# Two-layer diffusion transformer block with three mixers and gated feed-forward

A Trainium2 kernel in Tile, and a series of changes to it. Each change is traced through the code, then its result is given.

The kernel keeps four residual tiles `R` in SBUF and runs two layers: the first on all four token tiles, the second with queries on tiles 2 and 3 only. Matrix products split each weight slab in `wload` into `hi` and `lo` parts, and each `mm3` call adds three TensorE matmuls for one `kk` of a slab into PSUM banks of tag `mm`, which are then evacuated. The modulation values come from `ada_group`, a generator that `ada_step` advances between weight slabs and `ada_flush` runs to its end; its results stand in the dictionaries `adaC` and `ggd`. The mixer heads are generators too, stepped in turn by `lockstep`. Tile orders readers after writers, and each tag's slots are handed on once all accessors of the earlier tile are done.

## The inputs

The reference program's inputs, by name, type and shape:

~~~text
x: float32 [1, 256, 1024]
c: float32 [1, 1024]
ctx: float32 [1, 256, 1024]
c_ctx: float32 [1024]
w_ada: float32 [2, 1024, 6144]
b_ada: float32 [2, 6144]
g_pre_mix: float32 [2, 1024]
g_post_mix: float32 [2, 1024]
g_pre_ffn: float32 [2, 1024]
g_post_ffn: float32 [2, 1024]
w_in: float32 [2, 1024, 4752]
b_in: float32 [2, 4752]
w_out: float32 [2, 1024, 1024]
ml_f_bias: float32 [2, 8]
ml_norm: float32 [2, 384]
hg_lb: float32 [2, 1024]
hg_norm: float32 [2, 256]
da_lambda: float32 [2, 4, 48]
da_norm: float32 [2, 96]
w_ffn_gate: float32 [2, 1024, 2816]
w_ffn_up: float32 [2, 1024, 2816]
w_ffn_down: float32 [2, 2816, 1024]
~~~

## The kernel

This version passes the check below. Parts that the changes do not touch are left out, as marked.

~~~python
import math
from contextlib import ExitStack
import numpy as np
import concourse.bass as bass
import concourse.tile as tile
from concourse import mybir
from concourse.masks import make_identity
from concourse._compat import with_exitstack
F32 = mybir.dt.float32
F32R = mybir.dt.float32r
U8 = mybir.dt.uint8
BF16 = mybir.dt.bfloat16
AF = mybir.ActivationFunctionType
ALU = mybir.AluOpType
AX = mybir.AxisListType
P = 128
D = 1024
KD = D // P
DEPTH = 2
EPS = 1e-6
NEG = -1e30
FLOOR = 1e-30
DFF = 2816
ML_H, ML_D = 4, 96
HG_H, HG_V = 4, 64
DA_H, DA_D, DA_V = 4, 48, 96
GRID_W = 64
O_MLQ, O_MLV, O_MLO, O_MLI = 0, 768, 1152, 1536
O_HGQ, O_HGF, O_HGV = 1552, 2064, 3088
O_DAQ, O_DAV = 3600, 4368
C_U, C_L, C_J, C_COS, C_SIN, C_N = 0, 128, 256, 384, 432, 480
LEVELS = (1, 2, 4, 8, 16, 32, 64)
def const_table():
    c = np.zeros((P, C_N), np.float32)
    j, t = np.arange(P)[:, None], np.arange(P)[None, :]
    c[:, C_U:C_U + P] = j <= t
    c[:, C_L:C_L + P] = j >= t
# ... lines 38 to 40 left out
    col = np.tile(np.arange(GRID_W), n // GRID_W).astype(np.float32)
    half = DA_D // 2
    inv = (np.float32(10000.0) ** (-np.arange(0, half, 2, dtype=np.float32) / np.float32(half))).astype(np.float32)
    ang = np.concatenate([row[:, None] * inv, col[:, None] * inv], axis=1).astype(np.float32)
    for i in range(2):
        c[:, C_COS + 24 * i:C_COS + 24 * i + 24] = np.cos(ang[i * P:(i + 1) * P])
        c[:, C_SIN + 24 * i:C_SIN + 24 * i + 24] = np.sin(ang[i * P:(i + 1) * P])
    return c
def mask_table():
    s, t = np.arange(P)[:, None], np.arange(P)[None, :]
    m = np.zeros((P, len(LEVELS), P), np.float32)
    for i, lv in enumerate(LEVELS):
        same = (s // (2 * lv)) == (t // (2 * lv))
        m[:, i, :] = same & ((s // lv) != (t // lv))
    return m.reshape(P, -1)
def vap(base, off, dims):
    return bass.AP(tensor=base.tensor, offset=base.offset + off,
                   ap=[list(base.ap[0])] + [list(d) for d in dims])
DUMP = None
AHEAD = 2000
def lockstep(*gens):
    gens = list(gens)
    while gens:
        for g in list(gens):
            try:
                next(g)
            except StopIteration:
                gens.remove(g)
@with_exitstack
def dit_block(ctx: ExitStack, tc: tile.TileContext, x, c, ctx_in, c_ctx, w_ada, b_ada, g_pre_mix,
# ... lines 71 to 73 left out
    V, S, G, PE, SY = nc.vector, nc.scalar, nc.gpsimd, nc.tensor, nc.sync
    def dump(name, ap):
        if DUMP is not None and name in DUMP:
            SY.dma_start(out=DUMP[name], in_=ap)
    pool = lambda name, bufs=1, **kw: ctx.enter_context(tc.tile_pool(name=name, bufs=bufs, **kw))
# ... lines 79 to 82 left out
    yp = pool("yp")
    wp = pool("wp")
    sm = pool("sm", 2)
    psm = pool("psm", 4, space=bass.MemoryType.PSUM)
# ... lines 87 to 90 left out
    def nm(s):
        uid[0] += 1
        return f"{s}_{uid[0]}"
    def pst(shape, mm=False):
        if mm:
            return psm.tile(shape, F32, tag="mm", name=nm("mm"))
        return psx.tile(shape, F32, tag="mx", name=nm("mx"))
    rows = const.tile([P, P], F32, tag="rows", name="rows")
# ... lines 99 to 101 left out
    def add_rows(key, src, eng):
        n = src.shape[0]
        pos[key] = nrow[0]
        eng.dma_start(out=rows[nrow[0]:nrow[0] + n, :], in_=src)
        nrow[0] += n
# ... lines 107 to 109 left out
    ident = const.tile([P, P], F32, tag="ident", name="ident")
# ... lines 111 to 113 left out
    cc = const.tile([P, 16], F32, tag="cc", name="cc")
    V.tensor_copy(cc, prow[:, 0:16])
    sig = const.tile([P, 16], F32, tag="sig", name="sig")
    S.activation(sig, cc, AF.Sigmoid)
    csil = const.tile([P, KD, 32], F32, tag="csil", name="csil")
    V.memset(csil, 0.0)
    for r in range(2):
        V.tensor_mul(csil[:, :, r], cc[:, 8 * r:8 * r + 8], sig[:, 8 * r:8 * r + 8])
    adaC, ggd = {}, {}
    def ada_group(l, g, early=None):
        ba = par.tile([P, 512], F32, tag="ba", name=nm("ba"))
        G.memset(ba, 0.0)
        for r in range(2):
            G.dma_start(out=ba[r::32, :], in_=b_ada[l, g * 2048:(g + 1) * 2048].rearrange("(j n) -> j n", j=4))
        ps = psa.tile([P, 512], F32, tag="ada", name=nm("ada"))
        for k in range(KD):
            raws = []
            for hf in range(2):
                if early is None:
                    raw = wp.tile([P, 1024], F32, tag="araw", name=nm("araw"), bufs=2)
                else:
                    raw = early.tile([P, 1024], F32, tag=f"e{k}{hf}", name=nm("araw"))
                SY.dma_start(out=raw, in_=w_ada[l, k * P:(k + 1) * P, g * 2048 + hf * 1024:g * 2048 + (hf + 1) * 1024])
                raws.append(raw)
            for j in range(4):
                PE.matmul(ps[32 * j:32 * j + 32, :], lhsT=csil[:, k, :],
                          rhs=raws[j // 2][:, (j % 2) * 512:(j % 2 + 1) * 512],
                          start=k == 0, stop=k == KD - 1, skip_group_check=True)
            if k < KD - 1:
                yield
        V.tensor_add(ba, ps, ba)
        pt = pst([P, 4, P])
        for c_ in range(4):
            PE.transpose(pt[:, c_, :], ba[:, c_ * P:(c_ + 1) * P], ident)
        cm = par.tile([P, 4, 4, 2], F32, tag=f"adaC{g}", name=nm("adaC"), bufs=2)
        V.tensor_copy(cm, vap(pt, 0, [[P, 4], [32, 4], [1, 2]]))
        adaC[l, g] = cm
        if g > 0:
            gp = par.tile([P, 512], F32, tag="gp", name=nm("gp"))
            G.memset(gp, 0.0)
            gsrc, j0 = (g_post_mix, 0) if g == 1 else (g_post_ffn, 2)
            for r in range(2):
                G.dma_start(out=gp[32 * j0 + r:32 * j0 + r + 33:32, :], in_=gsrc[l].rearrange("(j n) -> j n", j=2))
            G.tensor_tensor(gp, gp, ba, op=ALU.mult)
            gd = drp.tile([2, D], F32, tag=f"gd{l}{g}", name=nm("gd"))
            for j in range(2):
                G.dma_start(out=gd[:, j * 512:(j + 1) * 512], in_=gp[32 * (j0 + j):32 * (j0 + j) + 2, :])
            ggd[l, g] = gd
        yield
    with tc.tile_pool(name="early", bufs=1, reuse_waits="tile") as early:
        for _ in ada_group(0, 0, early):
            pass
    pending = []
    pace = [0, 1]
    def ada_step():
        pace[0] += 1
        if pending and pace[0] % pace[1] == 0:
            try:
                next(pending[0])
            except StopIteration:
                pending.pop(0)
                ada_step_now()
    def ada_step_now():
        if pending:
            try:
                next(pending[0])
            except StopIteration:
                pending.pop(0)
                ada_step_now()
    def ada_flush():
        while pending:
            ada_step_now()
    R = []
    for t in range(4):
        r = res.tile([P, D], F32, tag=f"R{t}", name=f"R{t}")
        src = ctx_in if t < 2 else x
        S.dma_start(out=r, in_=src[0, (t % 2) * P:(t % 2 + 1) * P, :])
        R.append(r)
    for l in range(DEPTH):
        add_rows(("gpm", l), r128(g_pre_mix[l]), G)
        add_rows(("gpf", l), r128(g_pre_ffn[l]), G)
# ... lines 195 to 201 left out
        for i in range(3):
            o = 0
            while o < P:
                a = (i * P + o) % DA_V
                n = min(P - o, DA_V - a)
# ... lines 207 to 212 left out
    cols = const.tile([P, P], F32, tag="cols", name="cols")
    V.tensor_copy(cols, prow)
    col = lambda key, i=0: cols[:, pos[key] + i:pos[key] + i + 1]
    ct = const.tile([P, C_N], F32, tag="ct", name="ct")
    G.dma_start(out=ct, in_=ctab)
    lmask = const.tile([P, len(LEVELS), P], U8, tag="lmask", name="lmask")
    with tc.tile_pool(name="mst", bufs=1, reuse_waits="tile") as mst_:
        lmf = mst_.tile([P, len(LEVELS), P], F32, tag="lmf", name="lmf")
        G.dma_start(out=lmf, in_=mtab.rearrange("p (l c) -> p l c", l=len(LEVELS)))
        V.tensor_copy(lmask, lmf)
    ones = const.tile([P, P], F32, tag="ones", name="ones")
    G.memset(ones, 1.0)
    mhalf = const.tile([P, 16], F32, tag="mhalf", name="mhalf")
    G.memset(mhalf, -0.5)
    Um, Lm, Jm = (ct[:, o:o + P] for o in (C_U, C_L, C_J))
    lbt = const.tile([P, 8, 8], F32, tag="lbt", name="lbt")
# ... lines 229 to 241 left out
    def wload(srcs):
        raw = wp.tile([P, 4, 256], F32, tag="wraw", name=nm("wraw"), bufs=3)
        hi = wp.tile([P, 4, 256], F32R, tag="whi", name=nm("whi"), bufs=2)
        lo = wp.tile([P, 4, 256], F32R, tag="wlo", name=nm("wlo"), bufs=2)
        n = 0
        for src in srcs:
            nk, w = src.shape[0] // P, src.shape[1]
            SY.dma_start(out=raw[:, :nk, n:n + w], in_=src.rearrange("(k p) n -> p k n", p=P))
            n += w
        with tc.high_priority(offset=AHEAD):
            S.copy(hi[:, :nk, :n], raw[:, :nk, :n])
            V.tensor_sub(lo[:, :nk, :n], raw[:, :nk, :n], hi[:, :nk, :n])
        return hi, lo
    def mm3(ps, lh, ll, rh, rl, first, last, start_flag=True):
        PE.matmul(ps, lhsT=lh, rhs=rh, start=first and start_flag, stop=False, skip_group_check=True)
        PE.matmul(ps, lhsT=lh, rhs=rl, start=False, stop=False, skip_group_check=True)
        PE.matmul(ps, lhsT=ll, rhs=rh, start=False, stop=last, skip_group_check=True)
    def gemm_tm(srcs, act, tiles, evac):
        n = sum(p.shape[-1] for p in srcs[0])
# ... lines 261 to 266 left out
        for si, pieces in enumerate(srcs):
            nk = pieces[0].shape[0] // P
            hi, lo = wload(pieces)
            for t in tiles:
                b = banks[t // 2]
                for kk in range(nk):
                    k = k0 + kk
                    first = si == 0 and kk == 0
                    last = si == len(srcs) - 1 and kk == nk - 1
                    mm3(b[:, t % 2, :n], act(0, k, t), act(1, k, t), hi[:, kk, :n], lo[:, kk, :n], first, last,
                        start_flag=(t // 2) not in started)
                    if first:
                        started.add(t // 2)
            k0 += nk
            ada_step()
        for tb, b in banks.items():
            tt = [t for t in tiles if t // 2 == tb]
            evac(tt, b[:, tt[0] % 2:tt[-1] % 2 + 1, :n])
    def gemm_cm(srcs, t0, t1, evac):
        n = srcs[0][0].shape[-1]
        banks = [pst([P, 512], mm=True) for _ in range(n // P)]
        k0 = 0
        for si, pieces in enumerate(srcs):
            nk = pieces[0].shape[0] // P
            hi, lo = wload(pieces)
            for cb, b in enumerate(banks):
                for kk in range(nk):
                    k = k0 + kk
                    mm3(b[:, :t1 - t0], hi[:, kk, cb * P:(cb + 1) * P], lo[:, kk, cb * P:(cb + 1) * P],
                        hT[0][:, k, t0:t1], hT[1][:, k, t0:t1],
                        si == 0 and kk == 0, si == len(srcs) - 1 and kk == nk - 1)
            k0 += nk
            ada_step()
        for cb, b in enumerate(banks):
            evac(cb, b[:, :t1 - t0])
    def w_src(w, c0, n):
        return [[w[kh * 512:(kh + 1) * 512, c0:c0 + n]] for kh in range(2)]
    def mod_cols(l, which):
        ga, ja = (0, 2) if which == 0 else (2, 0)
        gs, js = (0, 0) if which == 0 else (1, 2)
        gk = "gpm" if which == 0 else "gpf"
        u = par.tile([P, 2, KD], F32, tag=f"u{which}", name=nm("u"))
        for r in range(2):
            V.scalar_tensor_tensor(
                out=u[:, r, :].rearrange("p (j c) -> p j c", j=2),
                in0=adaC[l, ga][:, :, ja:ja + 2, r].rearrange("p c j -> p j c"), scalar=1.0,
                in1=cols[:, pos[gk, l]:pos[gk, l] + 8].rearrange("p (j c) -> p j c", j=2),
                op0=ALU.add, op1=ALU.mult)
        return (lambda r, k: u[:, r, k:k + 1]), (lambda r, k: adaC[l, gs][:, k % 4, js + k // 4, r:r + 1])
    def rstd(ss, n, width):
        o = sm.tile([P, 4], F32, tag="rstd", name=nm("rstd"), bufs=8)
        G.tensor_scalar(o[:, :width], ss, 1.0 / n, EPS, ALU.mult, ALU.add)
        G.tensor_tensor(o[:, :width], o[:, :width], mhalf[:, :width], op=ALU.pow)
        return o[:, :width]
    hT = [hp.tile([P, KD, 512], F32R, tag=f"hT{i}", name=f"hT{i}") for i in range(2)]
    hact = lambda i, k, t: hT[i][:, k, t * P:(t + 1) * P]
    def norm_T(u, s, hf, scr):
        r = 1 if hf == 0 else 0
        xs = []
        for t in (2 * hf, 2 * hf + 1):
            xn = scr.tile([P, D], F32, tag="xn", name=nm("xn"), bufs=2)
            ss = sm.tile([P, 1], F32, tag="ss", name=nm("ss"), bufs=4)
            S.activation(xn, R[t], AF.Square, accum_out=ss)
            rs = rstd(ss, D, 1)
            V.tensor_scalar_mul(xn, R[t], rs)
            xs.append(xn)
        for kp in range(KD // 2):
            pt = pst([P, 2, 2, P])
            for kk in range(2):
                for i in range(2):
                    PE.transpose(pt[:, kk, i, :], xs[i][:, (2 * kp + kk) * P:(2 * kp + kk + 1) * P], ident)
            h = scr.tile([P, 2, 256], F32, tag="hs", name=nm("hs"), bufs=2)
            for kk in range(2):
                k = 2 * kp + kk
                src = pt[:, kk].rearrange("p a b -> p (a b)")
                if kk == 0:
                    S.activation(h[:, kk], src, AF.Identity, bias=s(r, k), scale=u(r, k))
                else:
                    V.tensor_scalar(h[:, kk], src, u(r, k), s(r, k), ALU.mult, ALU.add)
            sl = slice(hf * 256, hf * 256 + 256)
            S.copy(hT[0][:, 2 * kp:2 * kp + 2, sl], h)
            V.tensor_sub(hT[1][:, 2 * kp:2 * kp + 2, sl], h, hT[0][:, 2 * kp:2 * kp + 2, sl])
    def post_norm(t, Z, zss, gg):
        s1 = sm.tile([P, 1], F32, tag="ss", name=nm("ss"), bufs=4)
        V.reduce_sum(s1, zss, axis=AX.X)
        rs = rstd(s1, D, 1)
        V.scalar_tensor_tensor(out=Z, in0=Z, scalar=rs, in1=gg, op0=ALU.mult, op1=ALU.mult)
        V.tensor_add(R[t], R[t], Z)
    def gate_rows(l, g, r, p_):
        t = p_.tile([P, D], F32, tag=f"gg{r}", name=nm("gg"))
        G.dma_start(out=t, in_=ggd[l, g][r].partition_broadcast(P))
        return t
    u0, s0 = mod_cols(0, 0)
    with tc.tile_pool(name="nrm", bufs=1, reuse_waits="tile") as scr:
        for hf in (0, 1):
            norm_T(u0, s0, hf, scr)
    for l in range(DEPTH):
        full = l == 0
        lam_init = 0.8 - 0.6 * math.exp(-0.3 * l)
        qt = (0, 1, 2, 3) if full else (2, 3)
        q0 = qt[0] * P
        halves = (0, 1) if full else (1,)
        if l == 0:
            dump("hT0", hT[0][:, :, :].bitcast(F32))
        if full:
            pending += [ada_group(0, 1), ada_group(0, 2)]
            pace[1] = 2
        mst = ExitStack()
        Y = {t: yp.tile([P, D], F32, tag=f"Y{t}", name=nm("Y")) for t in qt}
        mix = mst.enter_context(tc.tile_pool(name=f"mix{l}", bufs=1, reuse_waits="tile"))
        def bias_rows(parts, tag):
            n = sum(p.shape[-1] for p in parts)
            b = mix.tile([P, 256], F32, tag="brow", name=nm("brow"), bufs=2)
            o = 0
            for p in parts:
                G.dma_start(out=b[:, o:o + p.shape[-1]], in_=p.partition_broadcast(P))
                o += p.shape[-1]
            return b[:, :n]
        def head_norm(src, nh, d, t, ycol, gated):
            w = nh * d
            sq = mix.tile([P, 384], F32, tag="hsq", name=nm("hsq"), bufs=1)
            V.tensor_mul(sq[:, :w], src, src)
            ss = sm.tile([P, 4], F32, tag="hss", name=nm("hss"), bufs=4)
            V.reduce_sum(ss[:, :nh], sq[:, :w].rearrange("p (h d) -> p h d", h=nh), axis=AX.X)
            rs = rstd(ss[:, :nh], d, nh)
            yv = Y[t][:, ycol:ycol + w]
            dst = sq[:, :w] if gated else yv
            V.tensor_tensor(dst.rearrange("p (h d) -> p h d", h=nh), src.rearrange("p (h d) -> p h d", h=nh),
                            rs.unsqueeze(2).to_broadcast([P, nh, d]), op=ALU.mult)
            if gated:
                V.tensor_mul(yv, yv, dst)
        Vda = mix.tile([P, 4, 384], F32, tag="Vda", name=nm("Vda"))
        Vml = mix.tile([P, 4, ML_H, ML_D + 1], F32, tag="Vml", name=nm("Vml"))
        G.memset(Vml[:, :, :, ML_D:ML_D + 1], 1.0)
        gt = mix.tile([P, 4, 16], F32, tag="gt", name=nm("gt"))
        Fs = mix.tile([P, 4, 2, 4], F32, tag="Fs", name=nm("Fs"))
        gpd = mix.tile([P, 4, 2, 32], F32, tag="gpd", name=nm("gpd"))
        Mr = mix.tile([64, 512], F32, tag="Mr", name=nm("Mr"))
        en = mix.tile([P, 4, 2, 4], F32, tag="en", name=nm("en"))
        b0 = bias_rows([b_in[l, O_DAV + 256:O_DAV + 384], b_in[l, O_MLI:O_MLI + 16], ml_f_bias[l]], "b")
        G.tensor_tensor(b0[:, 136:144], b0[:, 136:144], b0[:, 144:152], op=ALU.add)
        def ev_gate0(tt, ps):
            V.tensor_tensor(Vda[:, tt[0]:tt[-1] + 1, 256:384], ps[:, :, 0:128],
                            b0[:, 0:128].unsqueeze(1).to_broadcast([P, 2, 128]), op=ALU.add)
            V.tensor_tensor(gt[:, tt[0]:tt[-1] + 1, :], ps[:, :, 128:144],
                            b0[:, 128:144].unsqueeze(1).to_broadcast([P, 2, 16]), op=ALU.add)
# ... lines 413 to 415 left out
        stg = mst.enter_context(tc.tile_pool(name=f"st{l}", bufs=1, reuse_waits="tile"))
        hst = ExitStack()
        hg = hst.enter_context(tc.tile_pool(name=f"hg{l}", bufs=1, reuse_waits="tile"))
        def ml_gates():
            lf = hg.tile([P, 4, 8], F32, tag="lf", name=nm("lf"))
            tmp = hg.tile([P, 4, 8], F32, tag="lft", name=nm("lft"))
# ... lines 422 to 445 left out
            cma = hg.tile([64, 512], F32, tag="cma", name=nm("cma"))
            cmb = hg.tile([64, 512], F32, tag="cmb", name=nm("cmb"))
# ... lines 448 to 465 left out
        Vhg = hg.tile([P, 4, 256], F32, tag="Vhg", name=nm("Vhg"))
        Ohg = {t: hg.tile([P, 256], F32, tag=f"Ohg{t}", name=nm("Ohg")) for t in qt}
# ... lines 468 to 472 left out
        nbf = const.tile([P, 8], F32, tag=f"nbf{l}", name=f"nbf{l}")
        G.tensor_scalar(nbf, cols[:, pos["bf", l]:pos["bf", l] + 8], -1.0, 0.0, ALU.mult, ALU.add)
        def hg_proj(hpair):
            for dd in range(2):
                def ev_f(cb, ps, dd=dd):
                    h = 2 * hpair + cb
                    if dd == 0:
                        Fh[h] = hg.tile([P, 2, 512], F32, tag="Fh", name=nm("Fh"), bufs=2)
                        Kh[h] = hg.tile([P, 2, 512], F32, tag="Kh", name=nm("Kh"), bufs=2)
# ... lines 482 to 491 left out
            def ev_q(cb, ps):
                h = 2 * hpair + cb
                Qh[h] = hg.tile([P, 512], F32, tag="Qraw", name=nm("Qraw"), bufs=2)
                S.activation(Qh[h][:, q0:], ps, AF.Sigmoid, bias=col(("bq", l), h))
                V.scalar_tensor_tensor(out=Qh[h][:, q0:], in0=ps, scalar=col(("bq", l), h), in1=Qh[h][:, q0:],
                                       op0=ALU.add, op1=ALU.mult)
            gemm_cm(w_src(w_in[l], O_HGQ + hpair * 256, 256), q0, 512, ev_q)
        nt = len(qt)
        def hg_mix(h):
            F_, K_, q_ = Fh[h], Kh[h], Qh[h]
            Q = hg.tile([P, 2, 512], F32, tag="Qd", name=nm("Qd"), bufs=2)
            ks = hg.tile([P, 512], F32, tag="Ck", name=nm("ksum"), bufs=2)
            att = hg.tile([P, 4, P], F32, tag="att", name=nm("att"), bufs=2)
            V.tensor_tensor(ks[:, q0:], K_[:, 0, q0:], K_[:, 1, q0:], op=ALU.add)
            pa = pst([P, 4, P])
            for t in qt:
                PE.matmul(pa[:, t, :], lhsT=ks[:, t * P:(t + 1) * P], rhs=q_[:, t * P:(t + 1) * P], start=True, stop=True)
            S.copy(att[:, qt[0]:], pa[:, qt[0]:])
            for e in range(2):
                V.tensor_mul(Q[:, e, q0:], q_[:, q0:], F_[:, 1 - e, q0:])
            yield
            T = F_
            for li, m in enumerate(LEVELS):
                n = 512 // m
                C = hg.tile([P, 512], F32, tag="Ck", name=nm("Ck"), bufs=2)
                npair = 256 // m
                pq0 = q0 // (2 * m)
                np_ = npair - pq0
                S.copy(C[:, q0:].rearrange("p (a b i) -> p b a i", b=2, i=m),
                       vap(K_, 2 * m * pq0, [[512 + m, 2], [2 * m, np_], [1, m]]))
                pl = pst([P, 4, P])
                for t in qt:
                    PE.matmul(pl[:, t, :].rearrange("p (a b i) -> p a b i", b=2, i=m), lhsT=C[:, t * P:(t + 1) * P],
                              rhs=vap(Q, t * P, [[2 * m, P // (2 * m)], [512 + m, 2], [1, m]]), start=True, stop=True)
                V.copy_predicated(att[:, qt[0]:], lmask[:, li, :].unsqueeze(1).to_broadcast([P, nt, P]), pl[:, qt[0]:])
                V.tensor_tensor(vap(K_, 0, [[512 + m, 2], [2 * m, npair], [1, m]]),
                                vap(K_, 0, [[512 + m, 2], [2 * m, npair], [1, m]]),
                                vap(T, 1, [[n - 1, 2], [2, npair], [0, m]]), op=ALU.mult)
                V.tensor_tensor(vap(Q, 2 * m * pq0, [[512 + m, 2], [2 * m, np_], [1, m]]),
                                vap(Q, 2 * m * pq0, [[512 + m, 2], [2 * m, np_], [1, m]]),
                                vap(T, n + 1 + 2 * pq0, [[-(n + 1), 2], [2, np_], [0, m]]), op=ALU.mult)
                T2 = hg.tile([P, 2, n // 2], F32, tag=f"T{li % 2}{h % 2}", name=nm("T"))
                V.tensor_tensor(T2, vap(T, 0, [[n, 2], [2, n // 2]]), vap(T, 1, [[n, 2], [2, n // 2]]), op=ALU.mult)
                T = T2
                yield
            att2 = hg.tile([P, 4, P], F32, tag="att2", name=nm("att2"), bufs=1)
            p2 = pst([P, 4, P])
            for t in qt:
                if t % 2 == 1:
                    lhs, rhs = K_[:, 0, (t - 1) * P:t * P], Q[:, 1, t * P:(t + 1) * P]
                else:
                    lhs, rhs = K_[:, 1, (t + 1) * P:(t + 2) * P], Q[:, 0, t * P:(t + 1) * P]
                PE.matmul(p2[:, t, :], lhsT=lhs, rhs=rhs, start=True, stop=True)
            S.copy(att2[:, qt[0]:], p2[:, qt[0]:])
            V.tensor_scalar_mul(Q[:, 1, 384:512], Q[:, 1, 384:512], T[:, 0, 2:3])
            V.tensor_scalar_mul(Q[:, 0, 256:384], Q[:, 0, 256:384], T[:, 1, 3:4])
            V.tensor_scalar_mul(K_[:, 0, 0:128], K_[:, 0, 0:128], T[:, 0, 1:2])
            V.tensor_scalar_mul(K_[:, 1, 128:256], K_[:, 1, 128:256], T[:, 1, 0:1])
            yield
            att3 = hg.tile([P, 2, 256], F32, tag="att3", name=nm("att3"), bufs=1)
            p3 = pst([P, 2, 256])
            for s_ in range(2):
                PE.matmul(p3[:, s_, :], lhsT=K_[:, 0, s_ * P:(s_ + 1) * P], rhs=Q[:, 1, 256:512], start=True, stop=False)
                PE.matmul(p3[:, s_, :], lhsT=K_[:, 1, s_ * P:(s_ + 1) * P], rhs=Q[:, 0, 256:512], start=False, stop=True)
            S.copy(att3, p3)
            po = pst([P, 4, HG_V])
            for t in qt:
# ... lines 559 to 571 left out
        def ev_g(tt, ps):
            for i, t in enumerate(tt):
                g_ = Y[t][:, 384:640]
                V.tensor_add(g_, ps[:, i], bg)
                sg = hg.tile([P, 256], F32, tag="sgt", name=nm("sgt"), bufs=1)
                S.activation(sg, g_, AF.Sigmoid)
                V.tensor_mul(g_, g_, sg)
# ... lines 579 to 584 left out
        def add_bias(dst, w, nb, bb):
            return lambda tt, ps: V.tensor_tensor(dst[:, tt[0]:tt[-1] + 1, w:w + nb], ps[:, :, :nb],
                                                  bb.unsqueeze(1).to_broadcast([P, len(tt), nb]), op=ALU.add)
        qk = stg.tile([P, 4, 768], F32, tag="qk", name=nm("qk"))
# ... lines 589 to 594 left out
        da = dst_.enter_context(tc.tile_pool(name=f"da{l}", bufs=1, reuse_waits="tile"))
        lv = da.tile([P, 4, DA_D], F32, tag="lv", name=nm("lv"))
        G.dma_start(out=lv, in_=da_lambda[l].rearrange("a d -> (a d)").partition_broadcast(P))
        lp = da.tile([P, 2, DA_D], F32, tag="lp", name=nm("lp"))
        V.tensor_mul(lp, lv[:, 0::2, :], lv[:, 1::2, :])
        lm = da.tile([P, 4], F32, tag="lm", name=nm("lm"))
# ... lines 601 to 604 left out
        qkT = [da.tile([P, 4, 512], F32, tag=f"qkT{i}", name=nm("qkT")) for i in range(2)]
        for t in range(4):
            pad = da.tile([P, 16, 64], F32, tag="e", name=nm("pad"), bufs=2)
# ... lines 608 to 612 left out
            else:
# ... lines 614 to 618 left out
                ra = da.tile([P, 16, 2, 12], F32, tag="ra", name=nm("ra"), bufs=1)
# ... lines 620 to 623 left out
                ra = da.tile([P, 16, 2, 12], F32, tag="ra", name=nm("ra"), bufs=1)
# ... lines 625 to 627 left out
            for i in range(2):
# ... lines 629 to 631 left out
                for pr_ in range(4):
                    PE.transpose(pt[:, pr_, :], pad[:, i * 8 + 2 * pr_:i * 8 + 2 * pr_ + 2, :].rearrange("p u d -> p (u d)"), ident)
                S.copy(qkT[i][:, :, t * P:(t + 1) * P], pt)
        for i in range(3):
            bb = bias_rows([b_in[l, O_MLV + i * 256:O_MLV + (i + 1) * 256]], "b")
            def ev_vo(tt, ps, i=i, bb=bb):
                c_ = 0
                while c_ < 256:
                    a = i * 256 + c_
                    if a < 384:
                        h, o = divmod(a, ML_D)
                        w = min(ML_D - o, 256 - c_, 384 - a)
                        V.tensor_tensor(Vml[:, tt[0]:tt[-1] + 1, h, o:o + w], ps[:, :, c_:c_ + w],
                                        bb[:, c_:c_ + w].unsqueeze(1).to_broadcast([P, len(tt), w]), op=ALU.add)
                    else:
                        w = 256 - c_
                        for j, t in enumerate(tt):
# ... lines 649 to 652 left out
                    c_ += w
            gemm_tm(w_src(w_in[l], O_MLV + i * 256, 256), hact, range(4) if i < 2 else qt, ev_vo)
        mqk = stg.tile([P, 4, 768], F32, tag="qk", name=nm("mqk"))
        for i in range(3):
            bb = bias_rows([b_in[l, O_MLQ + i * 256:O_MLQ + (i + 1) * 256]], "b")
            gemm_tm(w_src(w_in[l], O_MLQ + i * 256, 256), hact, qt if i == 0 else range(4), add_bias(mqk, i * 256, 256, bb))
        sc = DA_D ** -0.5
        def da_tile(t):
            nk = 512 if t >= 2 else 256
            n_ = nk // P
            Oda = da.tile([P, 384], F32, tag="Oda", name=nm("Oda"), bufs=2)
            for h in range(DA_H):
                mx = sm.tile([P, 8], F32, tag="damx", name=nm("damx"), bufs=4)
                pp = []
                for j in range(2):
                    ps = pst([P, 512], mm=True)
                    PE.matmul(ps[:, :nk], lhsT=qkT[0][64 * j:64 * j + DA_D, h, t * P:(t + 1) * P],
                              rhs=qkT[1][64 * j:64 * j + DA_D, h, :nk], start=True, stop=True)
                    V.reduce_max(mx[:, j:j + 1], ps[:, :nk], axis=AX.X)
                    pp.append(ps)
                V.tensor_scalar_mul(mx[:, 2:4], mx[:, 0:2], -sc)
                e = da.tile([P, 2, 512], F32, tag="e", name=nm("e"), bufs=2)
                for j in range(2):
                    S.activation(e[:, j, :nk], pp[j][:, :nk], AF.Exp, bias=mx[:, 2 + j:3 + j], scale=sc, accum_out=mx[:, 4 + j:5 + j])
                yield
                V.reciprocal(mx[:, 6:8], mx[:, 4:6])
                V.tensor_mul(mx[:, 7:8], mx[:, 7:8], lm[:, 3:4])
                a = e[:, 0]
                V.tensor_scalar_mul(a[:, :nk], a[:, :nk], mx[:, 6:7])
                V.scalar_tensor_tensor(out=a[:, :nk], in0=e[:, 1, :nk], scalar=mx[:, 7:8], in1=a[:, :nk], op0=ALU.mult, op1=ALU.add)
                pt = pst([P, 4, P])
                for kt in range(n_):
                    PE.transpose(pt[:, kt, :], a[:, kt * P:(kt + 1) * P], ident)
                aT = da.tile([P, 4, P], F32, tag="aT", name=nm("aT"), bufs=2)
                S.copy(aT[:, :n_], pt[:, :n_])
                yield
                po = pst([P, DA_V])
                for kt in range(n_):
                    PE.matmul(po, lhsT=aT[:, kt, :], rhs=Vda[:, kt, h * DA_V:(h + 1) * DA_V],
                              start=kt == 0, stop=kt == n_ - 1)
                S.copy(Oda[:, h * DA_V:(h + 1) * DA_V], po)
                yield
            head_norm(Oda, DA_H, DA_V, t, 640, False)
        ml = dst_.enter_context(tc.tile_pool(name=f"ml{l}", bufs=1, reuse_waits="tile"))
        Oml = {t: ml.tile([P, 384], F32, tag=f"Oml{t}", name=nm("Oml")) for t in qt}
# ... lines 698 to 700 left out
        def ml_head(h):
            mT = ml.tile([ML_D, 2, 512], F32, tag="mT", name=nm("mT"), bufs=2)
# ... lines 703 to 714 left out
            for hf in halves:
                lo, hi = hf * 256, hf * 256 + 256
                W = {}
                for d_ in range(2):
# ... lines 719 to 721 left out
                    for s_ in range(2 * hf + 2):
# ... lines 723 to 725 left out
                        Dt = ml.tile([P, 256], F32, tag=f"Dt{d_}{s_}", name=nm("Dt"), bufs=2)
# ... lines 727 to 751 left out
                rd = sm.tile([P, 2, 2], F32, tag="rd", name=nm("rd"), bufs=4)
# ... lines 753 to 762 left out
        def chain(*gens):
            for g in gens:
                yield from g
        gcol = par.tile([P, KD], F32, tag="gcol", name=nm("gcol"))
        G.tensor_scalar(gcol[:, 0:3], cols[:, pos["gml", l]:pos["gml", l] + 3], 1.0, 0.0, ALU.mult, ALU.add)
        G.tensor_scalar(gcol[:, 3:5], cols[:, pos["ghg", l]:pos["ghg", l] + 2], 1.0, 0.0, ALU.mult, ALU.add)
        G.tensor_scalar(gcol[:, 5:8], cols[:, pos["gda", l]:pos["gda", l] + 3], 1.0 - lam_init, 0.0, ALU.mult, ALU.add)
        def y_T(hf):
            for kp in range(KD // 2):
                pt = pst([P, 2, 2, P])
                for kk in range(2):
                    for i in range(2):
                        PE.transpose(pt[:, kk, i, :], Y[2 * hf + i][:, (2 * kp + kk) * P:(2 * kp + kk + 1) * P], ident)
                for kk in range(2):
                    k = 2 * kp + kk
                    src = pt[:, kk].rearrange("p a b -> p (a b)")
                    dh = hT[0][:, k, hf * 256:hf * 256 + 256]
                    S.activation(dh, src, AF.Copy, scale=gcol[:, k:k + 1])
                    V.scalar_tensor_tensor(out=hT[1][:, k, hf * 256:hf * 256 + 256], in0=src, scalar=gcol[:, k:k + 1],
                                           in1=dh, op0=ALU.mult, op1=ALU.subtract)
        Z, zss = {}, {}
        def out_proj(hf):
            tt_ = (2 * hf, 2 * hf + 1)
            for t in tt_:
                Z[t] = yp.tile([P, D], F32, tag=f"Y{t}", name=nm("Z"))
                zss[t] = sm.tile([P, 4], F32, tag=f"zss{t}", name=nm("zss"))
            for cb in range(4):
                def ev_z(tt, ps, cb=cb):
                    for i, t in enumerate(tt):
                        V.tensor_copy(Z[t][:, cb * 256:(cb + 1) * 256], ps[:, i])
                        sq = sm.tile([P, 256], BF16, tag="sqz", name=nm("sqz"), bufs=1)
                        S.activation(sq, ps[:, i], AF.Square, accum_out=zss[t][:, cb:cb + 1])
                gemm_tm(w_src(w_out[l], cb * 256, 256), hact, tt_, ev_z)
        if full:
            lockstep(chain(*[ml_head(h) for h in range(ML_H)]), chain(da_tile(0), da_tile(1)))
            for t in qt:
                head_norm(Oml[t], ML_H, ML_D, t, 0, True)
            y_T(0)
            lockstep(da_tile(2), da_tile(3))
        else:
            lockstep(chain(*[ml_head(h) for h in range(ML_H)]), chain(da_tile(2), da_tile(3)))
            for t in qt:
# ... lines 805 to 808 left out
        dst_.close()
        if full:
            out_proj(0)
        y_T(1)
        mst.close()
        out_proj(1)
        ada_flush()
        if l + 1 < DEPTH:
            pending += [ada_group(l + 1, g) for g in range(3)]
            pace[1] = 2
        with tc.tile_pool(name=f"ff{l}", bufs=1, reuse_waits="tile") as ff:
            gg1 = {r: gate_rows(l, 1, r, ff) for r in ((1, 0) if full else (0,))}
            u1, s1_ = mod_cols(l, 1)
            for hf in halves:
                for t in (2 * hf, 2 * hf + 1):
                    post_norm(t, Z[t], zss[t], gg1[1 - hf])
                norm_T(u1, s1_, hf, ff)
            if l == 0:
                for t in qt:
                    dump(f"R{t}", R[t])
            Z = {t: yp.tile([P, D], F32, tag=f"Y{t}", name=nm("Z")) for t in qt}
            gg = {r: gate_rows(l, 2, r, ff) for r in ((0, 1) if full else (0,))}
            zss = {t: sm.tile([P, 4], F32, tag=f"zss{t}", name=nm("zss")) for t in qt}
            groups = [(0, 8), (8, 8), (16, 6)]
            for gi, (c0, ncb) in enumerate(groups):
                GT = {}
                for cp in range(ncb // 2):
                    cc_ = (c0 + 2 * cp) * P
                    GT[cp] = [ff.tile([P, 2, 512], F32R, tag=f"GT{i}", name=nm("GT"), bufs=4) for i in range(2)]
                    parts = [(q0, 512)]
                    if full and gi == 0 and cp == 0:
                        parts = [(0, 256), (256, 512)]
                    for a, b in parts:
                        n = b - a
                        sgs = {}
                        def ev_gate(cb, ps):
                            sg = ff.tile([P, 512], F32, tag="sg", name=nm("sg"), bufs=3)
                            S.activation(sg[:, :n], ps, AF.Silu)
                            sgs[cb] = sg
                        def ev_up(cb, ps):
                            sg = sgs[cb]
                            V.tensor_mul(sg[:, :n], sg[:, :n], ps)
                            S.copy(GT[cp][0][:, cb, a:b], sg[:, :n])
                            V.tensor_sub(GT[cp][1][:, cb, a:b], sg[:, :n], GT[cp][0][:, cb, a:b])
                        gemm_cm(w_src(w_gate[l], cc_, 256), a, b, ev_gate)
                        gemm_cm(w_src(w_up[l], cc_, 256), a, b, ev_up)
                last = gi == len(groups) - 1
                if last and l + 1 < DEPTH:
                    ada_flush()
                    u0, s0 = mod_cols(l + 1, 0)
                for tt_ in ([(0, 1), (2, 3)] if last and full else [qt]):
                    for cb in range(4):
                        srcs = []
                        k = 0
                        while k < ncb:
                            nk = min(4, ncb - k)
                            srcs.append([w_down[l, (c0 + k) * P:(c0 + k + nk) * P, cb * 256:(cb + 1) * 256]])
                            k += nk
                        def ev_d(tt, ps, cb=cb, gi=gi):
                            for i, t in enumerate(tt):
                                zs = Z[t][:, cb * 256:(cb + 1) * 256]
                                if gi == 0:
                                    V.tensor_copy(zs, ps[:, i])
                                else:
                                    V.tensor_add(zs, zs, ps[:, i])
                                if last:
                                    sq = sm.tile([P, 256], BF16, tag="sqz", name=nm("sqz"), bufs=1)
                                    S.activation(sq, zs, AF.Square, accum_out=zss[t][:, cb:cb + 1])
                        gemm_tm(srcs, lambda i, k, t: GT[k // 2][i][:, k % 2, t * P:(t + 1) * P], tt_, ev_d)
                    if last:
                        for t in tt_:
                            post_norm(t, Z[t], zss[t], gg[1 if t < 2 else 0])
                            if l == DEPTH - 1:
                                SY.dma_start(out=out[0, (t - 2) * P:(t - 1) * P, :], in_=R[t])
                        if l + 1 < DEPTH:
                            norm_T(u0, s0, tt_[0] // 2, ff)
_INS = ['x', 'c', 'ctx', 'c_ctx', 'w_ada', 'b_ada', 'g_pre_mix', 'g_post_mix', 'g_pre_ffn', 'g_post_ffn',
        'w_in', 'b_in', 'w_out', 'ml_f_bias', 'ml_norm', 'hg_lb', 'hg_norm', 'da_lambda', 'da_norm',
        'w_ffn_gate', 'w_ffn_up', 'w_ffn_down']
def kernel(**inputs):
    import concourse.bacc as _bacc
    from concourse.bass_utils import run_bass_kernel_spmd as _run
    nc = _bacc.Bacc("TRN2", target_bir_lowering=False, num_devices=1)
# ... lines 892 to 894 left out
    for name, a in named:
        arrays[f"in_{name}_dram"] = a
        args.append(nc.dram_tensor(f"in_{name}_dram", a.shape, mybir.dt.from_np(a.dtype), kind="ExternalInput").ap())
    args.append(nc.dram_tensor("out_0_dram", (1, 256, D), F32, kind="ExternalOutput").ap())
# ... lines 899 to 903 left out
~~~

## The check

Each version is built for the chip and then run in the instruction-level simulator with its race detector on. The run must end, and the outputs must be finite and agree with the reference within bounds. A version can fail by a data race (a PSUM bank conflict among them), a semaphore race, a deadlock, NaN or inf, wrong values, a read of memory that it has not written, or a refusal by the build. The simulator fills memory that was never written with NaN and refuses most reads of bytes that still belong to an earlier tile. Tile gives a tile its slot at its first write; tiles of one tag take their slots in the order in which the code first writes them, while other ready work may be reordered; a deadlock over slots is found when the kernel is built.

## Change 1, to the kernel above

~~~diff
--- before.py
+++ after.py
@@ -57,7 +57,7 @@
     return bass.AP(tensor=base.tensor, offset=base.offset + off,
                    ap=[list(base.ap[0])] + [list(d) for d in dims])
 DUMP = None
-AHEAD = 2000
+FILLER = 1000000
 def lockstep(*gens):
     gens = list(gens)
     while gens:
@@ -120,7 +120,7 @@
     for r in range(2):
         V.tensor_mul(csil[:, :, r], cc[:, 8 * r:8 * r + 8], sig[:, 8 * r:8 * r + 8])
     adaC, ggd = {}, {}
-    def ada_group(l, g, early=None):
+    def ada_group(l, g):
         ba = par.tile([P, 512], F32, tag="ba", name=nm("ba"))
         G.memset(ba, 0.0)
         for r in range(2):
@@ -129,18 +129,13 @@
         for k in range(KD):
             raws = []
             for hf in range(2):
-                if early is None:
-                    raw = wp.tile([P, 1024], F32, tag="araw", name=nm("araw"), bufs=2)
-                else:
-                    raw = early.tile([P, 1024], F32, tag=f"e{k}{hf}", name=nm("araw"))
+                raw = wp.tile([P, 1024], F32, tag="araw", name=nm("araw"), bufs=2)
                 SY.dma_start(out=raw, in_=w_ada[l, k * P:(k + 1) * P, g * 2048 + hf * 1024:g * 2048 + (hf + 1) * 1024])
                 raws.append(raw)
             for j in range(4):
                 PE.matmul(ps[32 * j:32 * j + 32, :], lhsT=csil[:, k, :],
                           rhs=raws[j // 2][:, (j % 2) * 512:(j % 2 + 1) * 512],
                           start=k == 0, stop=k == KD - 1, skip_group_check=True)
-            if k < KD - 1:
-                yield
         V.tensor_add(ba, ps, ba)
         pt = pst([P, 4, P])
         for c_ in range(4):
@@ -159,30 +154,7 @@
             for j in range(2):
                 G.dma_start(out=gd[:, j * 512:(j + 1) * 512], in_=gp[32 * (j0 + j):32 * (j0 + j) + 2, :])
             ggd[l, g] = gd
-        yield
-    with tc.tile_pool(name="early", bufs=1, reuse_waits="tile") as early:
-        for _ in ada_group(0, 0, early):
-            pass
-    pending = []
-    pace = [0, 1]
-    def ada_step():
-        pace[0] += 1
-        if pending and pace[0] % pace[1] == 0:
-            try:
-                next(pending[0])
-            except StopIteration:
-                pending.pop(0)
-                ada_step_now()
-    def ada_step_now():
-        if pending:
-            try:
-                next(pending[0])
-            except StopIteration:
-                pending.pop(0)
-                ada_step_now()
-    def ada_flush():
-        while pending:
-            ada_step_now()
+    ada_group(0, 0)
     R = []
     for t in range(4):
         r = res.tile([P, D], F32, tag=f"R{t}", name=f"R{t}")
@@ -248,9 +220,8 @@
             nk, w = src.shape[0] // P, src.shape[1]
             SY.dma_start(out=raw[:, :nk, n:n + w], in_=src.rearrange("(k p) n -> p k n", p=P))
             n += w
-        with tc.high_priority(offset=AHEAD):
-            S.copy(hi[:, :nk, :n], raw[:, :nk, :n])
-            V.tensor_sub(lo[:, :nk, :n], raw[:, :nk, :n], hi[:, :nk, :n])
+        S.copy(hi[:, :nk, :n], raw[:, :nk, :n])
+        V.tensor_sub(lo[:, :nk, :n], raw[:, :nk, :n], hi[:, :nk, :n])
         return hi, lo
     def mm3(ps, lh, ll, rh, rl, first, last, start_flag=True):
         PE.matmul(ps, lhsT=lh, rhs=rh, start=first and start_flag, stop=False, skip_group_check=True)
@@ -278,7 +249,6 @@
                     if first:
                         started.add(t // 2)
             k0 += nk
-            ada_step()
         for tb, b in banks.items():
             tt = [t for t in tiles if t // 2 == tb]
             evac(tt, b[:, tt[0] % 2:tt[-1] % 2 + 1, :n])
@@ -296,7 +266,6 @@
                         hT[0][:, k, t0:t1], hT[1][:, k, t0:t1],
                         si == 0 and kk == 0, si == len(srcs) - 1 and kk == nk - 1)
             k0 += nk
-            ada_step()
         for cb, b in enumerate(banks):
             evac(cb, b[:, :t1 - t0])
     def w_src(w, c0, n):
@@ -360,6 +329,9 @@
     with tc.tile_pool(name="nrm", bufs=1, reuse_waits="tile") as scr:
         for hf in (0, 1):
             norm_T(u0, s0, hf, scr)
+    with tc.high_priority(offset=-FILLER):
+        for l, g in ((0, 1), (0, 2), (1, 0), (1, 1), (1, 2)):
+            ada_group(l, g)
     for l in range(DEPTH):
         full = l == 0
         lam_init = 0.8 - 0.6 * math.exp(-0.3 * l)
@@ -368,9 +340,6 @@
         halves = (0, 1) if full else (1,)
         if l == 0:
             dump("hT0", hT[0][:, :, :].bitcast(F32))
-        if full:
-            pending += [ada_group(0, 1), ada_group(0, 2)]
-            pace[1] = 2
         mst = ExitStack()
         Y = {t: yp.tile([P, D], F32, tag=f"Y{t}", name=nm("Y")) for t in qt}
         mix = mst.enter_context(tc.tile_pool(name=f"mix{l}", bufs=1, reuse_waits="tile"))
@@ -812,10 +781,6 @@
         y_T(1)
         mst.close()
         out_proj(1)
-        ada_flush()
-        if l + 1 < DEPTH:
-            pending += [ada_group(l + 1, g) for g in range(3)]
-            pace[1] = 2
         with tc.tile_pool(name=f"ff{l}", bufs=1, reuse_waits="tile") as ff:
             gg1 = {r: gate_rows(l, 1, r, ff) for r in ((1, 0) if full else (0,))}
             u1, s1_ = mod_cols(l, 1)
@@ -829,6 +794,8 @@
             Z = {t: yp.tile([P, D], F32, tag=f"Y{t}", name=nm("Z")) for t in qt}
             gg = {r: gate_rows(l, 2, r, ff) for r in ((0, 1) if full else (0,))}
             zss = {t: sm.tile([P, 4], F32, tag=f"zss{t}", name=nm("zss")) for t in qt}
+            if l + 1 < DEPTH:
+                u0, s0 = mod_cols(l + 1, 0)
             groups = [(0, 8), (8, 8), (16, 6)]
             for gi, (c0, ncb) in enumerate(groups):
                 GT = {}
@@ -853,9 +820,6 @@
                         gemm_cm(w_src(w_gate[l], cc_, 256), a, b, ev_gate)
                         gemm_cm(w_src(w_up[l], cc_, 256), a, b, ev_up)
                 last = gi == len(groups) - 1
-                if last and l + 1 < DEPTH:
-                    ada_flush()
-                    u0, s0 = mod_cols(l + 1, 0)
                 for tt_ in ([(0, 1), (2, 3)] if last and full else [qt]):
                     for cb in range(4):
                         srcs = []
~~~

The change turns `ada_group` from a stepped generator into a plain function, issues the five remaining groups before the layer loop at priority `-FILLER`, drops the raised priority in `wload`, and moves the next layer's `mod_cols` earlier. Two things are to be checked: whether `mx` and `araw` tiles of the deferred groups can always get slots in code order, and whether `adaC` and `ggd` are written before each reader.

Each group passes 16 slabs through the two `araw` slots. A slab's readers are two matmuls of its own `k`, and the DMA that needs the slot again is written in the next `k`, after them. `ps` ends at `V.tensor_add(ba, ps, ba)` and the `mx` tile `pt` at the copy into `cm`, both inside the group. A group reads `csil`, `ident`, weights, biases and gains, nothing made in the layer loop. `-FILLER` delays these writes and later `mx` tiles queue behind them, yet every wait points to earlier code, so no circle can close.

Group (0, 0) is traced before `mod_cols(0, 0)`, the other five before `for l in range(DEPTH)`, so each lookup finds its entry and Tile orders the read after the write. Each tag `adaC{g}` receives two tiles, one per layer, and has `bufs=2`; each `gd{l}{g}` is a tag of its own. The earlier `mod_cols(l + 1, 0)` writes `u0` anew; the first `u0` tile was last read by the `norm_T` calls ahead of the layer loop.

Verdict: it passes the check.

Result: the version passed the check.

## Change 2, on top of change 1

~~~diff
--- before.py
+++ after.py
@@ -499,7 +499,7 @@
                 V.tensor_tensor(vap(Q, 2 * m * pq0, [[512 + m, 2], [2 * m, np_], [1, m]]),
                                 vap(Q, 2 * m * pq0, [[512 + m, 2], [2 * m, np_], [1, m]]),
                                 vap(T, n + 1 + 2 * pq0, [[-(n + 1), 2], [2, np_], [0, m]]), op=ALU.mult)
-                T2 = hg.tile([P, 2, n // 2], F32, tag=f"T{li % 2}{h % 2}", name=nm("T"))
+                T2 = hg.tile([P, 2, n // 2], F32, tag="Ta" if li % 2 == 0 else "Tb", name=nm("T"))
                 V.tensor_tensor(T2, vap(T, 0, [[n, 2], [2, n // 2]]), vap(T, 1, [[n, 2], [2, n // 2]]), op=ALU.mult)
                 T = T2
                 yield
~~~

The change names the `T2` tiles in `hg_mix` by level parity alone, `Ta` or `Tb`, where the tag also carried the head's parity. Two things are to be checked: whether each `Ta` or `Tb` slot can be released by one head before another head's first write needs it, and whether the last `T` of a head stays intact until the four `V.tensor_scalar_mul` calls read it.

The pool `hg` is opened with `bufs=1`, so `Ta` and `Tb` have one slot each. `hg_proj(hpair)` prepares two heads, A and B; `hg_mix` yields after each level, and `lockstep` takes one step of each generator per round, so the heads alternate. A level's tile is read at the next level by the `K_` product, the `Q` product and the product that writes the next `T2`. First writes stand in the order A0, B0, A2 for `Ta` and A1, B1 for `Tb`.

A0 takes `Ta`. A1 takes `Tb` and finishes the reads of A0, so B0 takes `Ta`. Now B1 needs `Tb`, which A1 holds until the product writing A2 has read it. A2 needs `Ta`, which B0 holds until the product writing B1 has read it. Both slots are held and each release needs the other write.

The last `T` of a head is level 6 in `Ta`, and its four readers would keep that slot. Neither head gets past level 2, so the build finds a deadlock.

Verdict: it deadlocks.

Result: the version deadlocked.

~~~text
DeadlockException: Deadlock detected!
Tile gcol_1671_10686 (needed by I-10687, InstTensorScalarPtr from kernel.py::736) is waiting for a slot of tag 'gcol' of pool 'par' (bufs=1); all of that tag's slots are held by gcol_523_3477.
Tile brow_416_2335 (needed by I-2336, InstDMACopy from kernel.py::351) is waiting for a slot of tag 'brow' of pool 'mix0' (bufs=2); all of that tag's slots are held by brow_291_1585, brow_407_2221.
Tile mm_312_1727 (needed by I-1735, InstMatmult from kernel.py::227) is waiting for a slot of tag 'mm' of pool 'psm' (bufs=4); all of that tag's slots are held by mm_292_1587, mm_293_1588, mm_304_1659, mm_305_1660.
Tile whi_325_1798 (needed by I-1801, InstTensorCopy from kernel.py::223) is waiting for a slot of tag 'whi' of pool 'wp' (bufs=2); all of that tag's slots are held by whi_315_1730, whi_318_1760.
[cut]
~~~

## Change 3, to the kernel above

~~~diff
--- before.py
+++ after.py
@@ -129,18 +129,13 @@
         for k in range(KD):
             raws = []
             for hf in range(2):
-                if early is None:
-                    raw = wp.tile([P, 1024], F32, tag="araw", name=nm("araw"), bufs=2)
-                else:
-                    raw = early.tile([P, 1024], F32, tag=f"e{k}{hf}", name=nm("araw"))
+                raw = wp.tile([P, 1024], F32, tag="araw", name=nm("araw"), bufs=2)
                 SY.dma_start(out=raw, in_=w_ada[l, k * P:(k + 1) * P, g * 2048 + hf * 1024:g * 2048 + (hf + 1) * 1024])
                 raws.append(raw)
             for j in range(4):
                 PE.matmul(ps[32 * j:32 * j + 32, :], lhsT=csil[:, k, :],
                           rhs=raws[j // 2][:, (j % 2) * 512:(j % 2 + 1) * 512],
                           start=k == 0, stop=k == KD - 1, skip_group_check=True)
-            if k < KD - 1:
-                yield
         V.tensor_add(ba, ps, ba)
         pt = pst([P, 4, P])
         for c_ in range(4):
~~~

The change makes `ada_group` load every weight slab into the two `araw` slots of `wp`, leaves the `early` pool without tiles, and removes the yield between `k` steps. Two things are to be checked: whether each `araw` slot is released by its matmuls before a later slab needs it, and whether a whole group traced in one `ada_step` can get its `ada` and `mx` slots among the open `gemm_tm` or `gemm_cm` banks.

The tag `araw` has `bufs=2` and one `k` takes both slots: `raws[0]` is read by the matmuls j = 0, 1 and `raws[1]` by j = 2, 3. All four stand before the two DMAs of the next `k` and need only their slab, `csil` and `ps`. So 16 slabs pass through two slots, each wait pointing to earlier code. `wp` already carried this tag, so it does not grow.

The one remaining `yield` follows the dictionary writes, so one `next` traces a whole group. The open banks, in `gemm_cm` two tiles of `mm`, belong to `psm`; the group takes `ada` from `psa` and `mx` from `psx`. Within the same step `V.tensor_add(ba, ps, ba)` ends `ps` and the copy into `cm` ends `pt`, so neither is held into later code. PSUM tiles are padded to a bank, and the Trainium skill's PSUM page states that a starting matmul clears written bits only in its own bank and quadrants, so open sums survive.

Verdict: it passes the check.

Result: the version passed the check.

## Change 4, to the kernel above

~~~diff
--- before.py
+++ after.py
@@ -248,9 +248,8 @@
             nk, w = src.shape[0] // P, src.shape[1]
             SY.dma_start(out=raw[:, :nk, n:n + w], in_=src.rearrange("(k p) n -> p k n", p=P))
             n += w
-        with tc.high_priority(offset=AHEAD):
-            S.copy(hi[:, :nk, :n], raw[:, :nk, :n])
-            V.tensor_sub(lo[:, :nk, :n], raw[:, :nk, :n], hi[:, :nk, :n])
+        S.copy(hi[:, :nk, :n], raw[:, :nk, :n])
+        V.tensor_sub(lo[:, :nk, :n], raw[:, :nk, :n], hi[:, :nk, :n])
         return hi, lo
     def mm3(ps, lh, ll, rh, rl, first, last, start_flag=True):
         PE.matmul(ps, lhsT=lh, rhs=rh, start=first and start_flag, stop=False, skip_group_check=True)
@@ -278,7 +277,6 @@
                     if first:
                         started.add(t // 2)
             k0 += nk
-            ada_step()
         for tb, b in banks.items():
             tt = [t for t in tiles if t // 2 == tb]
             evac(tt, b[:, tt[0] % 2:tt[-1] % 2 + 1, :n])
~~~

The change issues the hi/lo split in `wload` at ordinary priority and removes the `ada_step` call from `gemm_tm`, so pending groups advance in `gemm_cm` and `ada_flush` only. Two things are to be checked: whether `wraw`, `whi` and `wlo` slots are released in an order that lets every later `wload` proceed, and whether `adaC` and `ggd` entries exist before `mod_cols` and `gate_rows` use them.

`raw` is read by `S.copy` and `V.tensor_sub` inside its own `wload`, and `wraw` has three slots. `hi` and `lo`, two slots each, are read by the `mm3` calls of the same `si` turn, which stand before the next `wload`. Whenever a slot is wanted back, its last reader is earlier in the code. Priority moves the split in time only; Tile still places it after its DMA and before its matmuls, so no circle of slots can form.

A group yields eight times, after k = 0 to 6 and after its entries are set. In layer 0, `ada_flush()` behind `out_proj(1)` finishes (0, 1) and (0, 2) before `gate_rows(l, 1, r, ff)` and `mod_cols(l, 1)`. Its feed-forward part has 11 values of `cp`, one of them in two parts: 24 `gemm_cm` calls of two turns. These 48 steps at `pace[1] = 2` advance 24 times, exactly 3 × 8 yields, and `ada_flush()` ahead of `mod_cols(l + 1, 0)` empties `pending`. Every lookup finds its entry.

Verdict: it passes the check.

Result: the version passed the check.

## Change 5, to the kernel above

~~~diff
--- before.py
+++ after.py
@@ -296,7 +296,6 @@
                         hT[0][:, k, t0:t1], hT[1][:, k, t0:t1],
                         si == 0 and kk == 0, si == len(srcs) - 1 and kk == nk - 1)
             k0 += nk
-            ada_step()
         for cb, b in enumerate(banks):
             evac(cb, b[:, :t1 - t0])
     def w_src(w, c0, n):
~~~

The change removes the `ada_step` call from `gemm_cm`, so pending `ada_group` generators advance only in `gemm_tm` and `ada_flush`. Two things are to be checked: whether every `adaC` and `ggd` entry is produced before `mod_cols` and `gate_rows` look it up, and whether groups traced at the new points can get their `araw`, `ba`, `ada` and `mx` slots in code order.

Groups (0, 1) and (0, 2) enter `pending` ahead of layer 0's mixer, and `ada_flush()` after `out_proj(1)` loops until `pending` is empty, before `gate_rows(l, 1, r, ff)` and `mod_cols(l, 1)`. For layer 1's groups, `gi` 0 and 1 each make four `gemm_tm` calls of two turns. These 16 steps at `pace[1] = 2` give 8 advances, the eight yields of group (1, 0). The `ada_flush()` ahead of `mod_cols(l + 1, 0)` then traces all of (1, 1) and (1, 2). No lookup precedes its entry.

At each `yield` between `k` steps the four matmuls reading both `araw` slots are already traced, so a paused group keeps no slab that later code must release. It keeps `ba` and `ps`, and groups run one after another from `pending[0]`. The last step ends `ps` at `V.tensor_add(ba, ps, ba)`, `pt` at the copy into `cm`, and `ba` at the transposes and the `gp` product, all before the next group's first write. In a flush, too, each slot wait points backwards.

Verdict: it passes the check.

Result: the version passed the check.
